# A change to a kernel

A Trainium2 kernel in Tile for eight cores. Each change is traced through the code before it is run; then its result is given, and at the end why.

## The inputs

From the reference program:

~~~python
D_MODEL = 1024
BATCH = 1
SEQ = 256
DEPTH = 2
GRID_W = 64
CTX_LEN = 256
HEAD_DIM = 64
ATTN_WIDTH = D_MODEL // 2
N_HEADS = ATTN_WIDTH // HEAD_DIM
N_KV_HEADS = N_HEADS // 4
GQA_GROUP = N_HEADS // N_KV_HEADS
KV_WIDTH = N_KV_HEADS * HEAD_DIM
ROPE_PAIRS = HEAD_DIM // 4
ROPE_THETA = 10000.0
Q_BLOCK = 128
ATTN_SCALE = HEAD_DIM ** -0.5
LRU_WIDTH = D_MODEL // 4
LRU_BLOCKS = 4
LRU_BLOCK = LRU_WIDTH // LRU_BLOCKS
LRU_CONV_W = 4
LRU_PAD = (2, 1)
LRU_C = 8.0
SC_WIDTH = D_MODEL // 4
SC_CONV_W = 3
SC_PAD = (1, 1)
MIX_WIDTH = ATTN_WIDTH + LRU_WIDTH + SC_WIDTH
IN_WIDTH = ATTN_WIDTH + 2 * KV_WIDTH + 2 * LRU_WIDTH + 3 * SC_WIDTH
D_FF = (8 * D_MODEL // 3 + 127) // 128 * 128
N_MOD = 9
EPS = 1e-6
kernel_name = 'hymba_style_diffusion_hybrid_block'
~~~

The reference program's inputs, by name, type and shape, before any split over the cores:

~~~text
x: bfloat16 [1, 256, 1024]
c: bfloat16 [1, 1024]
ctx: bfloat16 [1, 256, 1024]
c_ctx: bfloat16 [1024]
w_mod: bfloat16 [2, 1024, 9216]
b_mod: bfloat16 [2, 9216]
norm_g: bfloat16 [2, 3, 1024]
w_ffn_in: bfloat16 [2, 2, 1024, 5632]
w_ffn_out: bfloat16 [2, 2, 2816, 1024]
w_in: bfloat16 [2, 1024, 2048]
q_norm_g: bfloat16 [2, 64]
k_norm_g: bfloat16 [2, 64]
lru_conv_w: bfloat16 [2, 4, 256]
lru_conv_b: bfloat16 [2, 256]
lru_wa: bfloat16 [2, 2, 4, 64, 64]
lru_ba: bfloat16 [2, 2, 256]
lru_wx: bfloat16 [2, 2, 4, 64, 64]
lru_bx: bfloat16 [2, 2, 256]
lru_lambda: bfloat16 [2, 2, 256]
sc_conv_w: bfloat16 [2, 3, 256]
sc_conv_b: bfloat16 [2, 256]
grp_norm_g: bfloat16 [2, 1024]
w_out: bfloat16 [2, 1024, 1024]
final_norm_g: bfloat16 [1024]
~~~

## The kernel

This version passes the check below. Parts that the changes do not touch are left out, as marked.

~~~python
import math
import ml_dtypes
import numpy as np
from concourse import mybir
import concourse.bass as bass
from concourse.kernels.custom_comms.mesh import tile_mesh_einops_device
AF = mybir.ActivationFunctionType
OP = mybir.AluOpType
AX = mybir.AxisListType
BF = mybir.dt.bfloat16
F32 = mybir.dt.float32
F16 = mybir.dt.float16
# ... lines 13 to 15 left out
N = 256
HN = 128
DFF = 352
CH = ((0, 128), (128, 128), (256, 96))
TW = 131
MAGIC = 1597463007.0
# ... lines 22 to 53 left out
def kernel(tc, ins, outs):
    nc = tc.nc
    out = outs[0]
    ins = {k: v[tuple([slice(None)] * len(v.shape))] for k, v in ins.items()}
    pid = nc.partition_id()
    kvh = pid // 4
    odd = pid % 2
    oth32 = (pid // 2) * 64 + (1 - odd) * 32
# ... lines 62 to 68 stand in the diff
    I32 = mybir.dt.int32
    with tc.sbuf_pool(name="w", bufs=1) as wp, tc.sbuf_pool(name="c", bufs=1) as cp, \
# ... lines 71 to 78 stand in the diff
        other = bass.ds(oth32, 32)
        PA = cp.tile([40, 128], BF, name="PA")
        d(out=PA[0:8], in_=ins["c_ctx"].rearrange("(k p) -> k p", p=128))
# ... lines 82 to 120 stand in the diff
            cols = [(0, 64, pid * 64), (64, 64, kvh * 64 + 512), (128, 32, pid * 32 + 768), (160, 32, oth32 + 768),
# ... lines 122 to 178 stand in the diff
        load_win(1, 1)
        load_wout(1, 1)
        idf = fc[:, 0:128]
        permf = fc[:, 128:256]
        blkf = fc[:, 256:384]
        cosf = fc[:, 384:640]
        sinf = fc[:, 640:896]
        idb = bc[:, 0:128]
        cbm = bc[0:64, 128:256]
        gsel = bc[:, 256:260]
        oneb = bc[:, 260:261]
        idh = cp.tile([128, 128], F16, name="idh")
        id0 = cp.tile([128, 128], F32, name="id0")
        eps = cp.tile([128, 1], F32, name="eps")
# ... lines 193 to 198 stand in the diff
        def small(shape, dt=F32):
            return pS_.tile(shape, dt, name="s")
        def rsqrt(src, n, scale, tag):
# ... lines 202 to 213 stand in the diff
            for t in range(2):
                mm(ps[:, t * 128:(t + 1) * 128], y[:, t:t + 1].to_broadcast([128, 128]), id0[:], start=True, stop=True)
            rb = rbt[h][rbi[h] % 2]
            rbi[h] += 1
            act(rb[:, 0:N], ps[:], AF.Copy)
            return rb
# ... lines 220 to 226 stand in the diff
            return ps
        def mod_ag(ps, nt, tag):
            sb = sp.tile([128, nt * 2], F32, name=f"ms{tag}")
            V.tensor_copy(sb[:], ps[:, 0:nt, :].rearrange("p t v -> p (t v)"))
# ... lines 231 to 253 stand in the diff
            sq = sp.tile([128, N], BF, name=f"sq{h}")
            act(sq[:], xr[h][:], AF.Square)
            V.tensor_scalar(S[:, 0:HN].bitcast(F16), xr[h][:], gcol, None, OP.mult)
            if sh is None:
# ... lines 258 to 264 stand in the diff
            V.tensor_copy(S[:, HN + 1:TW], ps[:])
# ... lines 266 to 298 stand in the diff
                if j not in bank:
                    bank[j] = pO.tile([128, 2, N], F32, name="o")
                for q in range(2):
# ... lines 302 to 327 stand in the diff
            x2 = sp.tile([128, N], F32, name=f"xr{h}", bufs=2)
            V.scalar_tensor_tensor(x2[:], ps[:], gate[l][:, n, h:h + 1], xr[h][:], OP.mult, OP.add)
# ... lines 330 to 337 stand in the diff
            sd = cp.tile([128, 3, 32], BF, name=f"sd{l}")
            for j in range(3):
                V.tensor_scalar(sd[64:96, j, :], idb[64:96, 64:96], P[64:96, 8 + j:9 + j], None, OP.mult)
            pg = cp.tile([128, 128], F32, name=f"pg{l}")
            V.tensor_scalar(pg[:], permf, P[:, 0:1], None, OP.mult)
            cg = cp.tile([128, N], F32, name=f"cosg{l}")
# ... lines 344 to 358 stand in the diff
            act(t1[:, 2:3], t1[:, 1:2], AF.Exp, scale=-1.0)
            act(t1[:, 3:4], t1[:, 2:3], AF.Ln, bias=1.0)
            s8 = cp.tile([64, 2], F32, name=f"s8{l}")
# ... lines 362 to 373 stand in the diff
                ps = pa.tile([128, 258], F32, name="a")
                for k in range(8):
                    mm(ps[:], WM[:, k, i * 128:(i + 1) * 128], rhs(T, k), start=(k == 0), stop=(k == 7))
# ... lines 377 to 397 stand in the diff
            mm(pn[:], blkf, sq[:], start=True, stop=True)
            pgt = pO.tile([128, N], F32, name="o")
            mm(pgt[:], gw[l][64:128, :], uc[64:128], start=True, stop=True)
            rq = sp.tile([128, N], F32, name="rq")
            act(rq[:], pn[:], AF.Ln, bias=eps[:])
            act(rq[:], rq[:], AF.Exp, scale=-0.5)
            tg = sp.tile([128, N], F32, name="tg")
            act(tg[:], pgt[:], AF.Relu, bias=gb[:])
            act(tg[:], tg[:], AF.Exp, scale=-1.0, bias=cl[:])
# ... lines 407 to 413 stand in the diff
                if full:
                    V.tensor_scalar(qT[:], zn[0:64], P[0:64, 0:1], None, OP.mult)
                V.tensor_scalar(ksl, zn[64:128], P[64:128, 0:1], None, OP.mult)
            else:
                pp = small([128, N])
                mm(pp[:], pg[:], zn[:], start=True, stop=True)
                t1 = sp.tile([128, N], F32, name="rt1")
# ... lines 421 to 443 left out
            if full:
                pSs = []
                for t in range(2):
                    pS = pa.tile([128, 512], F32, name="a")
                    mm(pS[:, 0:nk * 128], qT[:, t * 128:(t + 1) * 128], kT[:, 0:nk * 128], start=True, stop=True)
                    pSs.append(pS)
                for t in range(2):
                    st = sp.tile([128, 4], F32, name="smx", bufs=2)
                    V.tensor_reduce(st[:, 0:1], pSs[t][:, 0:nk * 128], AX.X, OP.max)
                    V.tensor_scalar(st[:, 1:2], st[:, 0:1], -0.125, None, OP.mult)
                    pr = sp.tile([128, 512], F16, name="prob", bufs=2)
                    act(pr[:, 0:nk * 128], pSs[t][:, 0:nk * 128], AF.Exp, scale=0.125, bias=st[:, 1:2], accum_out=st[:, 2:3])
# ... lines 456 to 462 stand in the diff
            hf = sp.tile([32, N], F32, name="hf", bufs=2)
            hb = sp.tile([32, N], F32, name="hb", bufs=2)
            i0 = 0.0 if h == 0 else hst[l][0][:, N - 1:N]
            i1 = 0.0 if h == 0 else hst[l][1][:, 0:1]
            V.tensor_tensor_scan(hf[:], aa[0:32], xi[0:32], i0, OP.mult, OP.add)
            dgs = []
            for t in range(2 if full else 0):
                V.reciprocal(sts[t][:, 3:4], sts[t][:, 2:3])
                dg = sp.tile([128, 128], F16, name="dg", bufs=2)
                V.tensor_scalar(dg[:], idh[:], sts[t][:, 3:4], None, OP.mult)
                dgs.append(dg)
            V.tensor_tensor_scan(hb[:, ::-1], aa[32:64, ::-1], xi[32:64, ::-1], i1, OP.mult, OP.add)
# ... lines 475 to 480 stand in the diff
                for kt in range(nk):
                    mm(pT[:, kt, :], prs[t][:, kt * 128:(kt + 1) * 128], dgs[t][:], start=True, stop=True)
                pTs.append(pT)
            PTs = []
            for t in range(2):
                PT = sp.tile([128, 4, 128], F16, name="PT", bufs=2)
                if t == 0:
                    act(PT[:, 0:nk], pTs[t][:, 0:nk], AF.Copy)
                else:
                    V.tensor_copy(PT[:, 0:nk], pTs[t][:, 0:nk])
                PTs.append(PT)
            po = pO.tile([64, N], F32, name="o")
# ... lines 493 to 499 stand in the diff
            zg = Z[96:128]
            act(G, zg, AF.Square)
            k0 = 2.0 * math.sqrt(2.0 / math.pi)
            V.tensor_scalar(G, G, 0.044715 * k0, k0, OP.mult, OP.add)
            V.tensor_tensor(G, G, zg, OP.mult)
            act(G, G, AF.Relu, bias=cl[96:128])
            act(G, G, AF.Exp, scale=-1.0, bias=cl[96:128])
# ... lines 507 to 519 left out
            act(sqm[:], raw[:], AF.Square)
            M = sp.tile([128, HN + 8], F32, name=f"M{h}")
            V.tensor_scalar(M[:, 0:HN].bitcast(F16), raw[:], P[:, 12:13], None, OP.mult)
            ps = small([128, 2, 4])
            for t in range(2):
                mm(ps[:, t, :], sqm[:, t * 128:(t + 1) * 128], gsel, start=True, stop=True)
            V.tensor_copy(M[:, HN:HN + 8], ps[:].rearrange("p t g -> p (t g)"))
# ... lines 527 to 535 stand in the diff
            y = rsqrt(ss[:], 8, 1.0, "m")
            se = sp.tile([128, 2, 128], F32, name="sse")
            V.tensor_copy(se[:].rearrange("p t (g c) -> p (t g) c", g=4), y[:].unsqueeze(2).broadcast_to([128, 8, 32]))
            ps = small([128, N])
            for t in range(2):
# ... lines 541 to 547 stand in the diff
                V.tensor_tensor(mn[:, 2 * q:2 * q + 2], MT[:, 2 * q:2 * q + 2, 0:HN].bitcast(F16),
                                rm[:].unsqueeze(1).broadcast_to([128, 2, N]), OP.mult)
            for r in range(8):
                mm(po[:], wmo[l][:, r, :], mn[:, r], start=(r == 0), stop=(r == 7))
            x2 = sp.tile([128, N], F32, name=f"xr{h}", bufs=2)
# ... lines 553 to 656 stand in the diff
            rc = rsqrt(rs[:], 2, 1.0 / 1024, 1)
            for t in range(2):
                ps = pa.tile([128, 8, 128], F16, name="a")
                for r in range(8):
                    nc.tensor.transpose(ps[:, r, :], T[:, r, t * 64:(t + 1) * 64].bitcast(F16), idh[:])
                ob = sp.tile([128, 8, 128], BF, name="ob", bufs=2)
                V.tensor_scalar(ob[:, 0:4], ps[:, 0:4], rc[:, t:t + 1], None, OP.mult)
                act(ob[:, 4:8], ps[:, 4:8], AF.Copy, scale=rc[:, t:t + 1])
                nc.sync.dma_start(out=out[0, t * 128:(t + 1) * 128, :], in_=ob[:].rearrange("p r d -> p (r d)"))
~~~

## The check

Each version is built for the chip and then run in the instruction-level simulator with its race detector on. The run must end, and the outputs must be finite and agree with the reference within bounds. A version can fail by a data race, a semaphore race, a deadlock, NaN or inf, wrong values, a read of memory that it has not written, or a refusal by the build. The simulator fills memory that was never written with NaN and refuses most reads of bytes that still belong to an earlier tile. Tile gives a tile its slot at its first write; tiles of one tag take their slots in the order in which the code first writes them, while other ready work may be reordered; a deadlock over slots is found when the kernel is built.

## Change 1, to the kernel above

~~~diff
--- before.py
+++ after.py
@@ -62,7 +62,13 @@
     f32c, bfc = _consts()
     f32d = nc.inline_tensor(f32c, name="f32c")
     bfd = nc.inline_tensor(bfc.astype(ml_dtypes.bfloat16), name="bfc")
-    act = nc.scalar.activation
+    table = [None]
+    def act(out, in_, func, **kw):
+        need = {AF.Exp: "natural_log_exp_and_others", AF.Ln: "natural_log_exp_and_others", AF.Silu: "silu_and_others"}.get(func)
+        if need and need != table[0]:
+            nc.scalar.preload_act_table_set(need)
+            table[0] = need
+        return nc.scalar.activation(out, in_, func, **kw)
     V = nc.vector
     mm = nc.tensor.matmul
     ET = mybir.EngineType
@@ -71,8 +77,8 @@
             tc.sbuf_pool(name="s", bufs=1) as sp, \
             tc.psum_pool(name="pa", bufs=3) as pa, tc.psum_pool(name="po", bufs=3) as pO, \
             tc.psum_pool(name="ps", bufs=2) as pS_:
-        silu_set = lambda: nc.scalar.preload_act_table_set("silu_and_others")
-        exp_set = lambda: nc.scalar.preload_act_table_set("natural_log_exp_and_others")
+        nc.scalar.preload_act_table_set("silu_and_others")
+        table[0] = "silu_and_others"
         d = nc.scalar.dma_start
         e = nc.sync.dma_start
         own = bass.ds(pid * 32, 32)
@@ -82,39 +88,63 @@
         d(out=PA[8:16], in_=ins["c"][0].rearrange("(k p) -> k p", p=128))
         bc = cp.tile([128, 264], BF, name="bc")
         d(out=bc[:], in_=bfd[:])
-        d(out=PA[16:24], in_=ins["norm_g"][0, 0].rearrange("(k p) -> k p", p=128))
-        d(out=PA[24:40], in_=ins["b_mod"][0, 0:2048].rearrange("(k p) -> k p", p=128))
-        wmA = wp.tile([128, 8, 256], BF, name="wmA")
-        e(out=wmA[:], in_=ins["w_mod"][0].rearrange("(k p) n -> p k n", p=128)[:, :, bass.ds(pid * 256, 256)])
+        e(out=PA[16:24], in_=ins["norm_g"][0, 0].rearrange("(k p) -> k p", p=128))
+        e(out=PA[24:40], in_=ins["b_mod"][0, 0:2048].rearrange("(k p) -> k p", p=128))
+        wmA = wp.tile([128, 8, 256], BF, name="wm256")
+        wmv = [ins["w_mod"][l].rearrange("(k p) n -> p k n", p=128) for l in range(2)]
+        e(out=wmA[:], in_=wmv[0][:, :, bass.ds(pid * 256, 256)])
         xin = [cp.tile([128, 2, 1024], BF, name=f"xin{h}") for h in range(2)]
-        for h, nm in ((0, "ctx"), (1, "x")):
-            e(out=xin[h][:], in_=ins[nm][0].rearrange("(a p) n -> p a n", p=128))
-        win, wout, wmx, wmo = {}, {}, {}, {}
-        paced = []
-        def wload(out, in_, free=False):
-            i = e(out=out, in_=in_)
-            if not free:
-                if len(paced) >= 2:
-                    tc.add_manual_dep(i.ins, paced[-2].ins.name,
+        xsrc = [ins[nm][0].rearrange("(a p) n -> p a n", p=128) for nm in ("ctx", "x")]
+        e(out=xin[0][:], in_=xsrc[0])
+        win, wout, wmx, wmo, wmd = {}, {}, {}, {}, {}
+        queue = []
+        last = [None]
+        credit = [0.0]
+        def later(cost, out, in_):
+            queue.append((cost, out, in_, key[0]))
+        key = [None]
+        def ensure(k):
+            while any(q[3] == k for q in queue):
+                pump(0.2)
+        def pump(us):
+            credit[0] += us
+            while queue and credit[0] > 0:
+                cost, o, i_, _ = queue.pop(0)
+                credit[0] -= cost
+                i = e(out=o, in_=i_)
+                if last[0] is not None:
+                    tc.add_manual_dep(i.ins, last[0].ins.name,
                                       mybir.DependencyInfo(mybir.DependencyClass.Sync, mybir.DependencyReason.DATA),
                                       reason="pace")
-                paced.append(i)
-        def load_win(l, f, free=False):
+            if not queue:
+                credit[0] = 0.0
+        def load_win(l, f):
+            key[0] = ("win", l, f)
             a = wp.tile([128, 8, 704], BF, name="win", bufs=2)
             v = ins["w_ffn_in"][l, f].rearrange("(k p) n -> p k n", p=128)
             for q in range(4):
                 ks = slice(q * 2, q * 2 + 2)
                 for g in range(2):
-                    wload(a[:, ks, g * DFF:(g + 1) * DFF], v[:, ks, bass.ds(pid * DFF + 2816 * g, DFF)], free)
+                    later(0.55, a[:, ks, g * DFF:(g + 1) * DFF], v[:, ks, bass.ds(pid * DFF + 2816 * g, DFF)])
             win[l, f] = a
-        def load_wout(l, f, free=False):
+        def load_wout(l, f):
+            key[0] = ("wou", l, f)
             b = wp.tile([128, 3, 1024], BF, name="wou", bufs=2)
             o = ins["w_ffn_out"][l, f]
-            wload(b[:, 0, :], o[0:128], free)
-            wload(b[:, 1, :], o[128:256], free)
-            wload(b[0:96, 2, :], o[256:352], free)
+            later(0.75, b[:, 0, :], o[0:128])
+            later(0.75, b[:, 1, :], o[128:256])
+            later(0.6, b[0:96, 2, :], o[256:352])
             wout[l, f] = b
+        def load_mod(l, m0, m1, bufs):
+            key[0] = ("mod", l, m0)
+            n = (m1 - m0) * 128
+            t = wp.tile([128, 8, n], BF, name=f"wm{n}", bufs=bufs)
+            step = 4 if n < 700 else 2
+            for q in range(0, 8, step):
+                later(0.36 * n * step / 512, t[:, q:q + step, :], wmv[l][:, q:q + step, bass.ds(1024 * m0 + pid * n, n)])
+            wmd[l, m0] = t
         def load_mix(l):
+            key[0] = ("mix", l)
             a = wp.tile([128, 8, 384], BF, name=f"wmx{l}")
             b = wp.tile([128, 8, 128], BF, name=f"wmo{l}")
             v = ins["w_in"][l].rearrange("(k p) n -> p k n", p=128)
@@ -122,57 +152,61 @@
                     (192, 32, pid * 32 + 1536), (224, 32, pid * 32 + 1280),
                     (256, 64, kvh * 64 + 640), (320, 32, pid * 32 + 1792), (352, 32, pid * 32 + 1024)]
             for o, n, s in cols:
-                wload(a[:, :, o:o + n], v[:, :, bass.ds(s, n)])
+                later(0.5 if n == 32 else 0.75, a[:, :, o:o + n], v[:, :, bass.ds(s, n)])
             w = ins["w_out"][l]
-            wload(b[0:64], w[0:512].rearrange("(r p) n -> p r n", p=64))
-            wload(b[64:96], w[512:768].rearrange("(r p) n -> p r n", p=32))
-            wload(b[96:128], w[768:1024].rearrange("(r p) n -> p r n", p=32))
+            later(0.75, b[0:64], w[0:512].rearrange("(r p) n -> p r n", p=64))
+            later(0.4, b[64:96], w[512:768].rearrange("(r p) n -> p r n", p=32))
+            later(0.4, b[96:128], w[768:1024].rearrange("(r p) n -> p r n", p=32))
             wmx[l], wmo[l] = a, b
-        load_win(0, 0, True)
         PR = cp.tile([26, 2, 128], BF, name="PR")
         V.memset(PR[:], 0.0)
+        PM = cp.tile([13, 2, 128], BF, name="PM")
+        V.memset(PM[:], 0.0)
         do = bass.ds(pid * 128, 128)
-        e(out=PR[13:22], in_=ins["b_mod"].rearrange("l (m e) -> m l e", m=9)[:, :, do])
-        e(out=PR[22:25], in_=ins["norm_g"].rearrange("l n e -> n l e")[:, :, do])
-        e(out=PR[25:26, 0], in_=ins["final_norm_g"].unsqueeze(0)[:, do])
-        load_wout(0, 0, True)
-        wmB = wp.tile([128, 8, 1152], BF, name="wmB")
-        v = ins["w_mod"][0].rearrange("(k p) n -> p k n", p=128)
-        for q in range(4):
-            ks = slice(q * 2, q * 2 + 2)
-            wload(wmB[:, ks, 0:896], v[:, ks, bass.ds(2048 + pid * 896, 896)], True)
         fc = cp.tile([128, 896], F32, name="fc")
-        e(out=fc[:], in_=f32d[:])
-        e(out=PR[0:1, :, 0:64], in_=ins["q_norm_g"].unsqueeze(0))
-        e(out=PR[0:1, :, 64:128], in_=ins["k_norm_g"].unsqueeze(0))
-        e(out=PR[1:5, :, 0:32], in_=ins["lru_conv_w"].rearrange("l j c -> j l c")[:, :, own])
-        e(out=PR[1:5, :, 32:64], in_=ins["lru_conv_w"].rearrange("l j c -> j l c")[:, :, other])
-        for o in (0, 32, 64):
-            e(out=PR[5:6, :, o:o + 32], in_=ins["lru_conv_b"].unsqueeze(0)[:, :, own])
-        e(out=PR[5:6, :, 96:128], in_=ins["lru_conv_b"].unsqueeze(0)[:, :, other])
-        for l in range(2):
-            e(out=PR[6:7, l, 0:64].rearrange("a (d e) -> a d e", d=2), in_=ins["lru_ba"][l].unsqueeze(0)[:, :, own])
-            e(out=PR[6:7, l, 64:128].rearrange("a (d e) -> a d e", d=2), in_=ins["lru_bx"][l].unsqueeze(0)[:, :, own])
-            e(out=PR[7:8, l, 0:64].rearrange("a (d e) -> a d e", d=2), in_=ins["lru_lambda"][l].unsqueeze(0)[:, :, own])
-        e(out=PR[8:11, :, 64:96], in_=ins["sc_conv_w"].rearrange("l j c -> j l c")[:, :, own])
-        e(out=PR[11:12, :, 96:128], in_=ins["sc_conv_b"].unsqueeze(0)[:, :, own])
-        e(out=PR[12:13, :, 0:64], in_=ins["grp_norm_g"].unsqueeze(0)[:, :, bass.ds(pid * 64, 64)])
-        e(out=PR[12:13, :, 64:96], in_=ins["grp_norm_g"].unsqueeze(0)[:, :, bass.ds(pid * 32 + 512, 32)])
-        e(out=PR[12:13, :, 96:128], in_=ins["grp_norm_g"].unsqueeze(0)[:, :, bass.ds(pid * 32 + 768, 32)])
         gw = [cp.tile([128, 128], BF, name=f"gw{l}") for l in range(2)]
         ocol = bass.ds(odd * 32, 32)
+        def p(k, out, in_):
+            key[0] = k
+            later(0.4, out, in_)
+        load_win(0, 0)
+        key[0] = "x1"
+        later(1.6, xin[1][:], xsrc[1])
+        load_mod(0, 2, 5, 1)
+        p("pr", PR[13:22], ins["b_mod"].rearrange("l (m e) -> m l e", m=9)[:, :, do])
+        p("pr", PR[22:25], ins["norm_g"].rearrange("l n e -> n l e")[:, :, do])
+        p("pr", PR[25:26, 0], ins["final_norm_g"].unsqueeze(0)[:, do])
+        load_wout(0, 0)
+        key[0] = "par"
+        later(1.4, fc[:], f32d[:])
+        p("par", PM[0:1, :, 0:64], ins["q_norm_g"].unsqueeze(0))
+        p("par", PM[0:1, :, 64:128], ins["k_norm_g"].unsqueeze(0))
+        p("par", PM[1:5, :, 0:32], ins["lru_conv_w"].rearrange("l j c -> j l c")[:, :, own])
+        p("par", PM[1:5, :, 32:64], ins["lru_conv_w"].rearrange("l j c -> j l c")[:, :, other])
+        for o in (0, 32, 64):
+            p("par", PM[5:6, :, o:o + 32], ins["lru_conv_b"].unsqueeze(0)[:, :, own])
+        p("par", PM[5:6, :, 96:128], ins["lru_conv_b"].unsqueeze(0)[:, :, other])
+        for l in range(2):
+            p("par", PM[6:7, l, 0:64].rearrange("a (d e) -> a d e", d=2), ins["lru_ba"][l].unsqueeze(0)[:, :, own])
+            p("par", PM[6:7, l, 64:128].rearrange("a (d e) -> a d e", d=2), ins["lru_bx"][l].unsqueeze(0)[:, :, own])
+            p("par", PM[7:8, l, 0:64].rearrange("a (d e) -> a d e", d=2), ins["lru_lambda"][l].unsqueeze(0)[:, :, own])
+        p("par", PM[8:11, :, 64:96], ins["sc_conv_w"].rearrange("l j c -> j l c")[:, :, own])
+        p("par", PM[11:12, :, 96:128], ins["sc_conv_b"].unsqueeze(0)[:, :, own])
+        p("par", PM[12:13, :, 0:64], ins["grp_norm_g"].unsqueeze(0)[:, :, bass.ds(pid * 64, 64)])
+        p("par", PM[12:13, :, 64:96], ins["grp_norm_g"].unsqueeze(0)[:, :, bass.ds(pid * 32 + 512, 32)])
+        p("par", PM[12:13, :, 96:128], ins["grp_norm_g"].unsqueeze(0)[:, :, bass.ds(pid * 32 + 768, 32)])
         for l in range(2):
             for o, nm in ((0, "lru_wa"), (64, "lru_wx")):
                 w = ins[nm][l].rearrange("d b k e -> (b k) d e")
                 for p0, rows in ((64, own), (96, other)):
-                    e(out=gw[l][p0:p0 + 32, o:o + 64].rearrange("p (d e) -> p d e", d=2), in_=w[rows, :, ocol])
+                    p("par", gw[l][p0:p0 + 32, o:o + 64].rearrange("p (d e) -> p d e", d=2), w[rows, :, ocol])
         load_mix(0)
+        load_mod(0, 5, 9, 1)
         load_win(0, 1)
         load_wout(0, 1)
-        wmod1 = wp.tile([128, 8, 1152], BF, name="wmB")
-        v = ins["w_mod"][1].rearrange("(k p) n -> p k n", p=128)
-        for q in range(8):
-            wload(wmod1[:, q, :], v[:, q, bass.ds(pid * 1152, 1152)])
+        load_mod(1, 0, 3, 1)
+        load_mod(1, 3, 7, 1)
+        load_mod(1, 7, 9, 1)
         load_win(1, 0)
         load_wout(1, 0)
         load_mix(1)
@@ -193,6 +227,7 @@
         tiny = cp.tile([128, 1], F32, name="tiny")
         cl = cp.tile([128, 1], F32, name="cl")
         PC = cp.tile([128, 2, 26], F32, name="PC")
+        PX = cp.tile([128, 2, 13], F32, name="PX")
         PCA = cp.tile([128, 40], F32, name="PCA")
         rbt = [[cp.tile([128, 258], F32, name=f"rb{h}{i}") for i in range(2)] for h in range(2)]
         rbi = [0, 0]
@@ -202,12 +237,16 @@
             v = sp.tile([128, n], F32, name=f"nv{tag}")
             y = sp.tile([128, n], F32, name=f"ny{tag}")
             a = sp.tile([128, n], F32, name=f"na{tag}")
-            V.tensor_scalar(v[:], src, scale, 1e-6, OP.mult, OP.add)
-            V.tensor_scalar(y[:].bitcast(I32), v[:].bitcast(I32), -0.5, MAGIC, OP.mult, OP.add)
-            for _ in range(3):
-                V.tensor_tensor(a[:], y[:], y[:], OP.mult)
-                V.scalar_tensor_tensor(a[:], a[:], -0.5, v[:], OP.mult, OP.mult)
-                V.scalar_tensor_tensor(y[:], a[:], 1.5, y[:], OP.add, OP.mult)
+            V.tensor_scalar(v[:], src, 0.5 * scale, 0.5e-6, OP.mult, OP.add)
+            V.tensor_scalar(y[:].bitcast(I32), v[:].bitcast(I32), -0.5, MAGIC - 4194304.0, OP.mult, OP.add)
+            for _ in range(2):
+                if n == 2:
+                    for t in range(2):
+                        V.scalar_tensor_tensor(a[:, t:t + 1], y[:, t:t + 1], v[:, t:t + 1], y[:, t:t + 1], OP.mult, OP.mult)
+                else:
+                    V.tensor_tensor(a[:], y[:], y[:], OP.mult)
+                    V.tensor_tensor(a[:], a[:], v[:], OP.mult)
+                V.scalar_tensor_tensor(y[:], a[:], 1.5, y[:], OP.subtract, OP.mult)
             return y
         def bcast_rows(h, y):
             ps = small([128, N])
@@ -220,7 +259,7 @@
         xr = [None, None]
         gpr, gate, shs = {}, {}, {}
         def mod_mm(w, nt):
-            ps = pO.tile([128, 72, 2], F32, name="o")
+            ps = pS_.tile([128, 72, 2], F32, name="s")
             for j in range(nt):
                 for k in range(8):
                     mm(ps[:, j, :], w[:, k, j * 128:(j + 1) * 128], c2[:, k, :], start=(k == 0), stop=(k == 7))
@@ -231,23 +270,24 @@
             G = sp.tile([128, 8, nt * 2], F32, name=f"mg{tag}")
             tile_mesh_einops_device(tc, G[:], sb[:], repeat="R p f -> S p R f", replica_groups=G8, stream=2)
             return G
-        def mod_fin(l, G, nt, m0):
-            md = sp.tile([128, 9, 2], F32, name=f"md{l}")
+        for l in range(2):
+            gpr[l] = cp.tile([128, 3, 2], F32, name=f"gpr{l}")
+            gate[l] = cp.tile([128, 3, 2], F32, name=f"gate{l}")
+            shs[l] = cp.tile([128, 3, 2, 2], F16, name=f"shs{l}")
+        def mod_fin(l, G, m0, m1):
+            k = m1 - m0
+            md = sp.tile([128, k, 2], F32, name=f"md{m0}")
             gv = G[:].rearrange("p r f -> p (r f)").rearrange("p (m r v) -> p m r v", r=8, v=2)
-            V.tensor_copy(md[:, m0:9].unsqueeze(2), gv[:, :, bass.ds(pid, 1), :])
-            V.tensor_tensor(md[:, m0:9], md[:, m0:9], PC[:, l, 13 + m0:22].unsqueeze(2).broadcast_to([128, 9 - m0, 2]), OP.add)
-            mdj = md[:].rearrange("p (n k) v -> p n k v", k=3)
-            n0 = 1 if m0 else 0
-            g = cp.tile([128, 3, 2], F32, name=f"gpr{l}")
-            V.tensor_scalar(g[:, n0:3], mdj[:, n0:3, 1, :], 1.0, None, OP.add)
-            V.tensor_tensor(g[:, n0:3], g[:, n0:3], PC[:, l, 22 + n0:25].unsqueeze(2).broadcast_to([128, 3 - n0, 2]), OP.mult)
-            gt = cp.tile([128, 3, 2], F32, name=f"gate{l}")
-            V.tensor_scalar(gt[:], mdj[:, :, 2, :], 0.5, None, OP.mult)
-            V.tensor_copy(gt[:, 1, :], mdj[:, 1, 2, :])
-            s = cp.tile([128, 3, 2, 2], F16, name=f"shs{l}")
-            V.memset(s[:], 0.0)
-            V.tensor_copy(s[:, n0:3, :, 0], mdj[:, n0:3, 0, :])
-            gpr[l], gate[l], shs[l] = g, gt, s
+            V.tensor_copy(md[:].unsqueeze(2), gv[:, :, bass.ds(pid, 1), :])
+            V.tensor_tensor(md[:], md[:], PC[:, l, 13 + m0:13 + m1].unsqueeze(2).broadcast_to([128, k, 2]), OP.add)
+            for m in range(m0, m1):
+                n = m // 3
+                if m % 3 == 0:
+                    V.tensor_copy(shs[l][:, n, :, 0], md[:, m - m0])
+                elif m % 3 == 1:
+                    V.tensor_scalar(gpr[l][:, n], md[:, m - m0], 1.0, PC[:, l, 22 + n:23 + n], OP.add, OP.mult)
+                else:
+                    V.tensor_scalar(gate[l][:, n], md[:, m - m0], 1.0 if n == 1 else 0.5, None, OP.mult)
         Tb = [None, None]
         def norm_send(h, gcol, sh):
             S = sp.tile([128, TW], F32, name=f"S{h}", bufs=2)
@@ -258,7 +298,7 @@
                 V.memset(S[:, HN:HN + 1], 0.0)
             else:
                 V.tensor_copy(S[:, HN:HN + 1].bitcast(F16), sh)
-            yield
+            yield 1.0, 1.9
             ps = small([128, 2])
             for t in range(2):
                 mm(ps[:, t:t + 1], sq[:, t * 128:(t + 1) * 128], oneb, start=True, stop=True)
@@ -266,33 +306,50 @@
             T = sp.tile([128, 8, TW], F32, name=f"T{h}", bufs=2)
             tile_mesh_einops_device(tc, T[:], S[:], repeat="R p f -> S p R f", replica_groups=G8, stream=h)
             Tb[h] = T
-        def rstd_bcast(h, T):
+            yield 0.1, 2.7
+        def rstd(h, T):
             ssum = sp.tile([128, 2], F32, name=f"ssum{h}")
             V.tensor_reduce(ssum[:], T[:, :, HN + 1:TW].rearrange("p r t -> p t r"), AX.X, OP.add)
-            return bcast_rows(h, rsqrt(ssum[:], 2, 1.0 / 1024, h))
+            return rsqrt(ssum[:], 2, 1.0 / 1024, h)
         rx = [None, None]
         def rhs(T, k):
             return T[:, k, 0:HN + 1].bitcast(F16)
-        def ffn(l, f, h, rb=None):
+        def ffn(l, f, h, rb=None, mid=None):
+            ensure(("win", l, f))
             W, WO = win[l, f], wout[l, f]
             T = Tb[h]
             hid = sp.tile([128, 3, N], F16, name=f"hid{h}")
-            for c, (o, m) in enumerate(CH):
-                z = []
+            def imm(c, g):
+                o, m = CH[c]
+                ps = pa.tile([128, 258], F32, name="a")
+                for k in range(8):
+                    last[0] = mm(ps[0:m], W[:, k, g * DFF + o:g * DFF + o + m], rhs(T, k), start=(k == 0), stop=(k == 7))
+                return ps
+            z, sg = {}, {}
+            def ev(c, g, ps):
+                m = CH[c][1]
+                zz = sp.tile([128, 258], F32, name=f"z{g}", bufs=2)
+                V.tensor_tensor(zz[0:m], ps[0:m], rb[0:m], OP.mult)
+                z[c, g] = zz
+                if g == 0:
+                    sg[c] = sp.tile([128, N], F32, name="sg", bufs=2)
+                    act(sg[c][0:m], zz[0:m, 0:N], AF.Silu, bias=zz[0:m, N:N + 1])
+                else:
+                    V.scalar_tensor_tensor(hid[0:m, c], zz[0:m, 0:N], zz[0:m, N:N + 1], sg[c][0:m], OP.add, OP.mult)
+            y = rstd(h, T) if rb is None else None
+            p0 = imm(0, 0)
+            yield 1.05, 1.05
+            p1 = imm(0, 1)
+            if rb is None:
+                rb = bcast_rows(h, y)
+            ev(0, 0, p0)
+            ev(0, 1, p1)
+            yield 1.05, 1.05
+            for c in (1, 2):
                 for g in range(2):
-                    ps = pa.tile([128, 258], F32, name="a")
-                    for k in range(8):
-                        mm(ps[0:m], W[:, k, g * DFF + o:g * DFF + o + m], rhs(T, k), start=(k == 0), stop=(k == 7))
-                    if rb is None:
-                        rb = rstd_bcast(h, T)
-                    zz = sp.tile([128, 258], F32, name=f"z{g}", bufs=2)
-                    V.tensor_tensor(zz[0:m], ps[0:m], rb[0:m], OP.mult)
-                    z.append(zz)
-                    if g == 0:
-                        sg = sp.tile([128, N], F32, name="sg", bufs=2)
-                        act(sg[0:m], zz[0:m, 0:N], AF.Silu, bias=zz[0:m, N:N + 1])
-                V.scalar_tensor_tensor(hid[0:m, c], z[1][0:m, 0:N], z[1][0:m, N:N + 1], sg[0:m], OP.add, OP.mult)
-                yield
+                    ev(c, g, imm(c, g))
+                    yield 1.05, 1.05
+            ensure(("wou", l, f))
             pt = sp.tile([128, 8, N], F16, name=f"pt{h}")
             bank = {}
             def omm(j, cs):
@@ -302,26 +359,27 @@
                     dd = (2 * j + q) * 128
                     for c in cs:
                         o, m = CH[c]
-                        mm(bank[j][:, q, :], WO[0:m, c, dd:dd + 128], hid[0:m, c], start=(c == 0), stop=(c == 2))
+                        last[0] = mm(bank[j][:, q, :], WO[0:m, c, dd:dd + 128], hid[0:m, c], start=(c == 0 and q == 0), stop=(c == 2 and q == 1))
             def oev(j):
                 if j % 2 == 0:
                     act(pt[:, 2 * j:2 * j + 2, :], bank[j][:], AF.Copy)
                 else:
                     V.tensor_copy(pt[:, 2 * j:2 * j + 2, :], bank[j][:])
-            omm(0, (0, 1, 2))
-            oev(0)
-            omm(1, (0, 1, 2))
-            oev(1)
-            yield
-            omm(2, (0, 1, 2))
-            oev(2)
+            for j in range(3):
+                omm(j, (0, 1))
+            yield 1.6, 1.6
+            if mid is not None:
+                mid()
+            for j in range(3):
+                omm(j, (2,))
+                oev(j)
+            yield 0.8, 0.8
             omm(3, (0, 1, 2))
             oev(3)
             rx[h] = sp.tile([128, 8, N], F16, name=f"rx{h}")
             tile_mesh_einops_device(tc, rx[h][:], pt[:], rearrange="R P S F -> S P R F", replica_groups=G8, stream=h)
-        def post(l, n, h, gcol, sh, skip=1):
-            for _ in range(skip):
-                yield
+            yield 0.8, 3.6
+        def post(l, n, h, gcol, sh):
             ps = small([128, N])
             for r in range(8):
                 mm(ps[:], idh[:], rx[h][:, r, :], start=(r == 0), stop=(r == 7))
@@ -330,8 +388,9 @@
             xr[h] = x2
             yield from norm_send(h, gcol, sh)
         mc = {}
+        s8s = {}
         def mix_consts(l):
-            P = PC[:, l, :]
+            P = PX[:, l, :]
             cd = cp.tile([64, 4, 128], BF, name=f"cd{l}")
             for j in range(4):
                 V.tensor_scalar(cd[:, j, :], cbm, P[0:64, 1 + j:2 + j], None, OP.mult)
@@ -344,15 +403,10 @@
             V.tensor_scalar(cg[:], cosf, P[:, 0:1], None, OP.mult)
             gb = cp.tile([128, 1], F32, name=f"gb{l}")
             V.tensor_scalar(gb[:], P[:, 6:7], CL, None, OP.add)
-            ub = [cp.tile([128, N + 3], F16, name=f"ub{l}{h}") for h in range(2)]
-            tb = [cp.tile([128, N + 2], F16, name=f"tb{l}{h}") for h in range(2)]
-            for h in range(2):
-                nc.gpsimd.memset(ub[h][:], 0.0)
-                nc.gpsimd.memset(tb[h][:], 0.0)
-            mc[l] = [cd, sd, pg, cg, None, gb, ub, tb,
+            mc[l] = [cd, sd, pg, cg, gb,
                      cp.tile([64, 512], F16, name=f"kT{l}"), cp.tile([128, 4, 64], F16, name=f"v{l}")]
         def lam_consts(l):
-            lam = PC[0:64, l, 7:8]
+            lam = PX[0:64, l, 7:8]
             t1 = sp.tile([64, 4], F32, name="lamt")
             act(t1[:, 0:1], lam, AF.Relu, scale=-1.0)
             act(t1[:, 1:2], lam, AF.Abs)
@@ -362,12 +416,15 @@
             V.tensor_tensor(t1[:, 0:1], t1[:, 0:1], t1[:, 3:4], OP.add)
             V.tensor_scalar(s8[:, 0:1], t1[:, 0:1], -8.0, None, OP.mult)
             V.tensor_scalar(s8[:, 1:2], t1[:, 0:1], -16.0, None, OP.mult)
-            mc[l][4] = s8
+            s8s[l] = s8
         hst = {}
+        ub = [cp.tile([128, N + 3], F16, name=f"ub{h}") for h in range(2)]
+        tb = [cp.tile([128, N + 2], F16, name=f"tb{h}") for h in range(2)]
         MTb = [None, None]
         def mixer(l, h, full):
-            P = PC[:, l, :]
-            cd, sd, pg, cosg, s8, gb, ub, tb, kT, vs = mc[l]
+            P = PX[:, l, :]
+            cd, sd, pg, cosg, gb, kT, vs = mc[l]
+            s8 = s8s[l]
             T = Tb[h]
             WM = wmx[l]
             def inproj(i):
@@ -377,21 +434,25 @@
                 return ps
             z = [sp.tile([128, 258], F32, name=f"z{i}", bufs=2) for i in range(3)]
             bias = [t[:, N:N + 1] for t in z]
+            ensure(("mix", l))
+            y = rstd(h, T)
             pB = inproj(1)
-            rb = rstd_bcast(h, T)
+            yield 1.0, 1.0
+            pA = inproj(0)
+            rb = bcast_rows(h, y)
             V.tensor_tensor(z[1][:], pB[:], rb[:], OP.mult)
-            pA = inproj(0)
             V.tensor_tensor(z[0][:], pA[:], rb[:], OP.mult)
+            yield 1.0, 1.0
             U = ub[h]
             act(U[:, 2:N + 2], z[1][:, 0:N], AF.Identity, bias=bias[1])
             sq = sp.tile([128, N], F32, name="sqA")
             act(sq[:], z[0][:, 0:N], AF.Square, bias=bias[0])
+            pC = inproj(2)
             pc = pO.tile([128, N], F32, name="o")
             for j in range(4):
                 mm(pc[:], cd[:, j, :], U[0:64, j:j + N], start=(j == 0), stop=(j == 3))
-            pC = inproj(2)
             V.tensor_tensor(z[2][:], pC[:], rb[:], OP.mult)
-            yield
+            yield 1.0, 1.2
             uc = sp.tile([128, N], F16, name="uc")
             act(uc[64:128], pc[64:128], AF.Identity, bias=P[64:128, 5:6])
             pn = small([128, N])
@@ -407,7 +468,7 @@
             zn = sp.tile([128, N], F32, name="zn")
             V.scalar_tensor_tensor(zn[:], z[0][:, 0:N], bias[0], rq[:], OP.add, OP.mult)
             act(tg[:], tg[:], AF.Ln, bias=1.0)
-            yield
+            yield 2.2, 2.4
             qT = sp.tile([64, N], F16, name="qT", bufs=2)
             ksl = kT[:, h * N:(h + 1) * N]
             if h == 0:
@@ -456,7 +517,7 @@
                     prs.append(pr)
                     sts.append(st)
             V.tensor_copy(vs[:, 2 * h:2 * h + 2, :], pv[:])
-            yield
+            yield 3.0, 3.5
             xi = sp.tile([64, N], F32, name="xi")
             V.tensor_tensor(xi[:], a2[:], ii[:], OP.mult)
             V.scalar_tensor_tensor(xi[:], pc[0:64], P[0:64, 5:6], xi[:], OP.add, OP.mult)
@@ -475,6 +536,7 @@
             hst[l] = (hf, hb)
             if not full:
                 return
+            yield 1.0, 1.0
             pTs = []
             for t in range(2):
                 pT = pO.tile([128, 4, 128], F32, name="o")
@@ -493,7 +555,7 @@
             for t in range(2):
                 for kt in range(nk):
                     mm(po[:, t * 128:(t + 1) * 128], vs[:, kt, :], PTs[t][:, kt, :], start=(kt == 0), stop=(kt == nk - 1))
-            yield
+            yield 1.0, 1.2
             raw = sp.tile([128, N], F32, name="raw", bufs=2)
             gq = sp.tile([128, N], F32, name="gq")
             G = gq[96:128]
@@ -527,9 +589,8 @@
             MT = sp.tile([128, 8, HN + 8], F32, name=f"MT{h}")
             tile_mesh_einops_device(tc, MT[:], M[:], repeat="R p f -> S p R f", replica_groups=G8, stream=h)
             MTb[h] = MT
-        def mix_out(l, h, gcol, sh, skip=1):
-            for _ in range(skip):
-                yield
+            yield 3.0, 6.0
+        def mix_out(l, h, gcol, sh):
             MT = MTb[h]
             ss = sp.tile([128, 8], F32, name="ssm")
             V.tensor_reduce(ss[:], MT[:, :, HN:HN + 8].rearrange("p r m -> p m r"), AX.X, OP.add)
@@ -541,7 +602,7 @@
                 mm(ps[:, t * 128:(t + 1) * 128], se[:, t], id0[:], start=True, stop=True)
             rm = sp.tile([128, N], F16, name="rmx")
             act(rm[:], ps[:], AF.Copy)
-            yield
+            yield 0.5, 2.0
             mn = sp.tile([128, 8, N], F16, name="mixn")
             po = small([128, N])
             for q in range(4):
@@ -553,104 +614,149 @@
             V.scalar_tensor_tensor(x2[:], po[:], gate[l][:, 1, h:h + 1], xr[h][:], OP.mult, OP.add)
             xr[h] = x2
             yield from norm_send(h, gcol, sh)
-        def run(main, *sides):
-            sides = [s for s in sides if s is not None]
-            for _ in main:
-                for s in sides:
-                    next(s, None)
-            for s in sides:
-                for _ in s:
-                    pass
-        with tc.manual_schedule(engines={ET.PE, ET.Activation, ET.DVE, ET.Pool}):
-            silu_set()
+        def startup():
             V.memset(eps[:], 1e-6)
             V.memset(tiny[:], 1e-18)
             V.memset(cl[:], CL)
             for h in range(2):
                 for i in range(2):
                     nc.gpsimd.memset(rbt[h][i][:], 1.0)
+                nc.gpsimd.memset(ub[h][:], 0.0)
+                nc.gpsimd.memset(tb[h][:], 0.0)
+                V.memset(shs[h][:], 0.0)
             ps = small([128, 16], BF)
             nc.tensor.transpose(ps[:], PA[0:16, :], idb[0:16, 0:16])
+            act(c2[:].rearrange("p k v -> p v k"), ps[:].rearrange("p (v k) -> p v k", v=2), AF.Silu)
+            V.tensor_copy(id0[:], idb)
+            V.tensor_copy(idh[:], idb)
+            psA = mod_mm(wmA, 2)
+            pump(1.2)
+            GA = mod_ag(psA, 2, "A")
+            return GA
+        def xprep(h, tag):
+            pool = pO if tag == "o" else pa
+            banks = []
+            for q in range(2):
+                t = pool.tile([128, 4, N], BF, name=tag)
+                for k in range(4):
+                    for a in range(2):
+                        kk = 4 * q + k
+                        nc.tensor.transpose(t[:, k, a * 128:(a + 1) * 128], xin[h][:, a, kk * 128:(kk + 1) * 128], idb)
+                banks.append(t)
+            ss = sp.tile([128, 2], F32, name=f"ssum{h}")
+            junk = sp.tile([128, 1024], BF, name="junk")
+            for t in range(2):
+                act(junk[:], xin[h][:, t, :], AF.Square, accum_out=ss[:, t:t + 1])
+            y = rsqrt(ss[:], 2, 1.0 / 1024, h)
+            t = small([128, N], BF)
+            for a in range(2):
+                nc.tensor.transpose(t[:, a * 128:(a + 1) * 128], xin[h][:, a, bass.ds(pid * 128, 128)], idb)
+            rb = bcast_rows(h, y)
+            xr[h] = sp.tile([128, N], F32, name=f"xr{h}", bufs=2)
+            V.tensor_copy(xr[h][:], t[:])
+            return banks, rb
+        def xfin(h, banks, fg, fs):
+            T = sp.tile([128, 8, TW], F32, name=f"T{h}", bufs=2)
+            shv = T[:, :, HN:HN + 1].bitcast(F16)
+            for k in range(8):
+                src = banks[k // 4][:, k % 4, :]
+                if k % 2 == 0:
+                    V.tensor_scalar(T[:, k, 0:HN].bitcast(F16), src, fg[:, k, h:h + 1], None, OP.mult)
+                else:
+                    act(T[:, k, 0:HN].bitcast(F16), src, AF.Copy, scale=fg[:, k, h:h + 1])
+            V.tensor_copy(shv[:, :, 0:1], fs[:, :, h:h + 1])
+            V.memset(shv[:, :, 1:2], 0.0)
+            Tb[h] = T
+        def modB():
+            ensure(("mod", 0, 2))
+            ensure("pr")
+            for l in range(2):
+                t = small([128, 26], BF)
+                nc.tensor.transpose(t[:], PR[:, l, :], idb[0:26, 0:26])
+                V.tensor_copy(PC[:, l, :], t[:])
+            mod_fin(0, mod_ag(mod_mm(wmd[0, 2], 3), 3, "B"), 2, 5)
+        def mods(l, m0, m1):
+            ensure(("mod", l, m0))
+            G = mod_ag(mod_mm(wmd[l, m0], m1 - m0), m1 - m0, f"{m0}")
+            yield 1.0, 3.0
+            mod_fin(l, G, m0, m1)
+            yield 0.5, 0.5
+        def mcols():
+            ensure("par")
+            for l in range(2):
+                t = small([128, 13], BF)
+                nc.tensor.transpose(t[:], PM[:, l, :], idb[0:13, 0:13])
+                V.tensor_copy(PX[:, l, :], t[:])
+        def mconsts():
+            mcols()
+            mix_consts(0)
+        def nrm(l, n, h):
+            return gpr[l][:, n, h:h + 1], shs[l][:, n, h]
+        def stream0(rb):
+            yield from ffn(0, 0, 0, rb, modB)
+            yield from post(0, 0, 0, *nrm(0, 1, 0))
+            for l in range(2):
+                lam_consts(l)
+            yield from mixer(0, 0, True)
+            yield from mix_out(0, 0, *nrm(0, 2, 0))
+            yield from ffn(0, 1, 0)
+            yield from post(0, 2, 0, *nrm(1, 0, 0))
+            yield from ffn(1, 0, 0)
+            yield from post(1, 0, 0, *nrm(1, 1, 0))
+            yield from mixer(1, 0, False)
+        def stream1(GA, fg, fs):
+            ensure("x1")
+            banks, rb = xprep(1, "a")
+            xfin(1, banks, fg, fs)
+            yield 1.5, 5.0
+            yield from ffn(0, 0, 1, rb, mconsts)
+            yield from post(0, 0, 1, *nrm(0, 1, 1))
+            yield from mods(0, 5, 9)
+            yield from mixer(0, 1, True)
+            yield from mods(1, 0, 3)
+            yield from mods(1, 3, 7)
+            yield from mods(1, 7, 9)
+            yield from mix_out(0, 1, *nrm(0, 2, 1))
+            yield from ffn(0, 1, 1)
+            mix_consts(1)
+            yield from post(0, 2, 1, *nrm(1, 0, 1))
+            yield from ffn(1, 0, 1)
+            yield from post(1, 0, 1, *nrm(1, 1, 1))
+            yield from mixer(1, 1, True)
+            yield from mix_out(1, 1, *nrm(1, 2, 1))
+            yield from ffn(1, 1, 1)
+            yield from post(1, 2, 1, PC[:, 0, 25:26], None)
+        with tc.manual_schedule(engines={ET.PE, ET.Activation, ET.DVE, ET.Pool}):
             c2 = cp.tile([128, 8, 2], F16, name="c2")
-            act(c2[:].rearrange("p k v -> p v k"), ps[:].rearrange("p (v k) -> p v k", v=2), AF.Silu)
-            psA = mod_mm(wmA, 2)
-            GA = mod_ag(psA, 2, "A")
+            GA = startup()
+            pump(4.5)
             ps = small([128, 40], BF)
             nc.tensor.transpose(ps[:], PA[:], idb[0:40, 0:40])
             V.tensor_copy(PCA[:], ps[:])
-            V.tensor_copy(id0[:], idb)
-            V.tensor_copy(idh[:], idb)
-            ys = []
-            for h in range(2):
-                ss = sp.tile([128, 2], F32, name=f"ssum{h}")
-                junk = sp.tile([128, 1024], BF, name="junk")
-                for t in range(2):
-                    act(junk[:], xin[h][:, t, :], AF.Square, accum_out=ss[:, t:t + 1])
-                ys.append(rsqrt(ss[:], 2, 1.0 / 1024, h))
-            rb0 = [bcast_rows(h, ys[h]) for h in range(2)]
-            for h in range(2):
-                t = small([128, N], BF)
-                for a in range(2):
-                    nc.tensor.transpose(t[:, a * 128:(a + 1) * 128], xin[h][:, a, bass.ds(pid * 128, 128)], idb)
-                xr[h] = sp.tile([128, N], F32, name=f"xr{h}", bufs=2)
-                V.tensor_copy(xr[h][:], t[:])
+            banks, rb = xprep(0, "o")
             gA = GA[:].rearrange("p r (t v) -> p (r t) v", v=2)
             fg = sp.tile([128, 8, 2], F32, name="fg")
             fs = sp.tile([128, 8, 2], F32, name="fs")
             V.tensor_tensor(fg[:], gA[:, 8:16], PCA[:, 32:40].unsqueeze(2).broadcast_to([128, 8, 2]), OP.add)
             V.scalar_tensor_tensor(fg[:], fg[:], 1.0, PCA[:, 16:24].unsqueeze(2).broadcast_to([128, 8, 2]), OP.add, OP.mult)
             V.tensor_tensor(fs[:], gA[:, 0:8], PCA[:, 24:32].unsqueeze(2).broadcast_to([128, 8, 2]), OP.add)
-            for h in range(2):
-                T = sp.tile([128, 8, TW], F32, name=f"T{h}", bufs=2)
-                shv = T[:, :, HN:HN + 1].bitcast(F16)
-                V.tensor_copy(shv[:, :, 0:1], fs[:, :, h:h + 1])
-                V.memset(shv[:, :, 1:2], 0.0)
-                for k in range(8):
-                    t = pa.tile([128, N], BF, name="a")
-                    for a in range(2):
-                        nc.tensor.transpose(t[:, a * 128:(a + 1) * 128], xin[h][:, a, k * 128:(k + 1) * 128], idb)
-                    if k % 2 == 0:
-                        V.tensor_scalar(T[:, k, 0:HN].bitcast(F16), t[:], fg[:, k, h:h + 1], None, OP.mult)
-                    else:
-                        act(T[:, k, 0:HN].bitcast(F16), t[:], AF.Copy, scale=fg[:, k, h:h + 1])
-                Tb[h] = T
-            def mods0():
-                yield
-                yield
-                yield
-                for l in range(2):
-                    t = small([128, 26], BF)
-                    nc.tensor.transpose(t[:], PR[:, l, :], idb[0:26, 0:26])
-                    V.tensor_copy(PC[:, l, :], t[:])
-                mod_fin(0, mod_ag(mod_mm(wmB, 7), 7, "B"), 7, 2)
-            def mconsts():
-                for l in range(2):
-                    mix_consts(l)
-                    yield
-            def mods1():
-                yield
-                mod_fin(1, mod_ag(mod_mm(wmod1, 9), 9, "1"), 9, 0)
-            def nrm(l, n, h):
-                return gpr[l][:, n, h:h + 1], shs[l][:, n, h]
-            run(ffn(0, 0, 0, rb0[0]), mods0())
-            run(ffn(0, 0, 1, rb0[1]), post(0, 0, 0, *nrm(0, 1, 0)), mconsts())
-            exp_set()
-            for l in range(2):
-                lam_consts(l)
-            run(mixer(0, 0, True), post(0, 0, 1, *nrm(0, 1, 1)))
-            run(mixer(0, 1, True), mix_out(0, 0, *nrm(0, 2, 0)), mods1())
-            silu_set()
-            run(ffn(0, 1, 0), mix_out(0, 1, *nrm(0, 2, 1), skip=0))
-            run(ffn(0, 1, 1), post(0, 2, 0, *nrm(1, 0, 0)))
-            run(ffn(1, 0, 0), post(0, 2, 1, *nrm(1, 0, 1)))
-            run(ffn(1, 0, 1), post(1, 0, 0, *nrm(1, 1, 0)))
-            exp_set()
-            run(mixer(1, 0, False), post(1, 0, 1, *nrm(1, 1, 1)))
-            run(mixer(1, 1, True))
-            silu_set()
-            run(mix_out(1, 1, *nrm(1, 2, 1)))
-            run(ffn(1, 1, 1))
-            run(post(1, 2, 1, PC[:, 0, 25:26], None))
+            xfin(0, banks, fg, fs)
+            pump(6.0)
+            gens = [stream0(rb), stream1(GA, fg, fs)]
+            ready = [0.0, 3.0]
+            clock = 0.0
+            while any(g is not None for g in gens):
+                s = min((i for i in range(2) if gens[i] is not None), key=lambda i: ready[i])
+                t = max(clock, ready[s])
+                try:
+                    busy, lat = next(gens[s])
+                except StopIteration:
+                    gens[s] = None
+                    continue
+                pump(0.7 * (t + busy - clock))
+                clock = t + busy
+                ready[s] = t + lat
+            pump(100.0)
             T = Tb[1]
             rs = sp.tile([128, 2], F32, name="rs")
             V.tensor_reduce(rs[:], T[:, :, HN + 1:TW].rearrange("p r t -> p t r"), AX.X, OP.add)
~~~

### Trace

1. Hunks in order:
   - `act` becomes a wrapper that tracks the loaded table.
   - Loads move into a paced `queue` (`later`/`pump`/`ensure`). `wmB` becomes tags wm384 and wm512, and wm256 is shared with `wmA`.
   - `PM`/`PX` (13 rows) take rows 0..12 of `PR`/`PC`.
   - `rsqrt` uses two iterations.
   - `mod_mm` moves to tag "s". `gpr`, `gate` and `shs` are pre-created and `mod_fin` takes m0..m1.
   - `ffn` is split, and its output matmul holds three "o" banks across a yield.
   - `ub`/`tb` become per h instead of per layer.
   - `mixer`, `post` and `mix_out` yield (busy, lat).
   - `run` is replaced by a clock over two generators.

2. Is `rsqrt` still right? v is half the old value, so its bit pattern is lower by 2^23. Times -0.5 that adds 4194304, and `MAGIC - 4194304.0` removes it. Each trip gives y·(a−1.5), with a = y·y·v, which flips the sign. `range(2)` flips twice, so y ends positive. For n=2 the scalar operand is `v[:, t:t + 1]`, a legal [P,1]. Two Newton steps leave about 5e-6 relative error. Closed.

3. Does the split accumulation lose partial sums? The bank is [128,2,256] fp32, exactly 2 KiB. The one start is `start=(c == 0 and q == 0)`. The Trainium skill's PSUM page says first_mm clears the written bits of the whole bank, and a later matmul without it overwrites where the bit is clear. So q=1, c=0 overwrites, q=1, c=1 adds, and c=2 adds to both after the yield. A start at q=1 would only have cleared q=0's bits. No other write to the bank lies between, because the slot is held. Values are right.

4. Can the three held "o" banks deadlock? PE is in program order. If the other stream first-writes an "o" tile between `omm(j, (0, 1))` and `omm(j, (2,))`, PE stops for ever; if it holds `pc` when three are wanted, PE can stop for ever. The clock must be run by hand. F1..F9 are the `ffn` segments, P1–P2 `post`, M1..M8 `mixer`, O1–O3 `mix_out`, D1–D2 `mods`.
   - s0 runs F1–F3 to 3.15, s1 prepares x to 4.65, s0 runs F4–F6 to 7.8 and F7 to 9.4. s1 F1 follows (tag "a" only), then s0 F8 at 10.45. Safe.
   - s1 F7 at 18.4 is followed by its own F8 at 20.0 and F9 at 20.8. s0 M1 comes at 21.6.
   - s0 M3 at 23.6 opens `pc`, and M6 at 32 reads it last. Between come s1 P1, P2 and D1, which use "s".
   - s1 M1 is at 37.5, M3 at 39.5, M6 at 47.7 and M7 at 48.7. s0 runs only O1–O3 between.

5. At 49.9 both are ready: 44.2+3.0+2.7 against 44.2+3.5+1.0+1.2. 2.7 and 1.2 differ by 1.5, a grid multiple, so the rounding is equal and `min` takes s0. s0 F1 runs, s1 M8 at 50.95, s0 F2–F4 to 57.1, s1 D1, s0 F5–F6, s1 D2, s0 F7 at 60.7, s1 D1 at 62.3 ("s"), s0 F8 at 63.3. Safe.
   In ffn(1,0,0), s0 F7 at 82.05 is followed by s1 F4 at 83.65 ("a") and s0 F8 at 84.7. s1 F7 at 88.4 and F8 at 90.0 are adjacent. No "o" conflict.

6. Is `mc[1]` present when s0 starts `mixer(1, 0, False)`? `mix_consts(1)` sits in s1 after F9. s0 P1 is at 90.8, s1 F9 at 91.8, s0 P2 at 92.7, so r1 = 90.8+1.0+3.6 and r0 = 90.8+1.9+2.7, both 95.4 on paper. On equality s0 would run first and the lookup would fail.
   Doubles there have spacing 2^-46. 2^46 ends in 4, so 1.9, 2.7 and 3.6 leave fractions .6, .8 and .4. r0 rounds up twice (+.6) and r1 rounds down (−.4). r1 is one spacing lower, so s1 goes first and `mix_consts(1)` precedes the read. Closed, narrowly.

7. The rest: s0 M1 at 96.4, M3 at 98.5, M4 at 99.7, s1 F1 at 101.9, s0 M5 at 102.95, s1 F2 at 105.95. Then s0 finishes with the scans and `hst[1]`. s1's F7 comes after that. In F2 one z0 and one z1 join the mixer's, within `bufs=2`. "a" holds at most F1's one bank beside the single tiles used by the other stream. No visible "s" tile is kept across a yield. M7 uses two `pT` and `po`, three "o", with `pc` already read.

8. Who writes each new read?
   - `PX`, `mc[0]` and `gw`: `mconsts` in s1 F8 at 20.0, after `ensure("par")`, before s0's `lam_consts` at 21.6.
   - `gpr[0]` n=1 and `gate[0]` n=0: `modB` at 10.45, before P1 at 16.25.
   - `gate[0]` n=1 and the n=2 values: D2 at 34, before O2 at 43.2.
   - `nrm(1, 0)`: D2 at 60.2, before 67.7. `nrm(1, 1)`: D2 at 65.3, before 90.8.
   - Weights: `ensure` precedes each first matmul. The `shs` second halves are cleared in `startup`.
   - `ub`/`tb` borders are cleared in `startup`. The printed write, `U[:, 2:N + 2]`, leaves them zero for layer 1. The `tb` write is in left-out lines.

9. Is `mod_fin` indexed right? Core r loads columns 1024·m0 + r·n, so its chunk t is r·k+t. The view `(m r v)` reads chunk m·8+pid, which is modulation m on the core's channels. PC columns reach 21 for biases and 24 for norms, with 25 final. `PM` row 12 is P's last column. The 13-wide bf16 transpose has an odd count; the PSUM page says this only zeroes the half-word after it, inside the padded bank and unread.

10. Can the loads block each other? Each tag's second tile lies later in the queue than everything needed to release the first. For win(1,1), emitted near clock 65, the release is s1's F6 at 87.35; only wou(1,1) and the final store lie behind it. The manual dependency points at an earlier matmul. wm256, wm384 and wm512 have had their old reads before reuse. SBUF shrinks: 18432 bytes of wmB become 14336, and two `ub`/`tb` sets go.

11. Is a table wrong anywhere? The wrapper preloads on each switch in emission order, and Activation is manually scheduled, so interleaved Silu and Exp each see their own set. Square, Copy, Relu and Abs leave the table as it is; the ScalarE page says cheap functions such as relu, copy and abs appear in every set.

12. Weighing: no fault was found. The riskiest point is the read of `mc[1]` at 95.4, closed by the rounding in step 6. Next are the three "o" banks, closed by the traced clock. What remains open is the left-out mixer lines. The forecast is a pass.

Verdict before the run: it passes the check (chance of passing: 76 in 100).

### Result

The version passed the check.

## Why change 1 passed

A near version read memory that it had not written, or went out of bounds:

~~~text
concourse.bass_interp.WorkerFailure: Worker process crashed during simulation: 1 (exit code 1), 2 (exit code 1), 4 (exit code 1), 5 (exit code 1), 6 (exit code 1), 7 (exit code 1), 8 (exit code 1)
Worker 1 raised RuntimeError: Attempt to read data for sbuf tensor wmx0_142 (id: 19) accessed memory that's partially uninitialized
(The other workers' errors are in this exception's `raised`, and on stderr.)
~~~

From that version to this one (the hunks that bear on the fault; 10 others are left out):

~~~diff
--- before.py
+++ after.py
@@ -102,9 +102,13 @@
         credit = [0.0]
         def later(cost, out, in_):
-            queue.append((cost, out, in_))
+            queue.append((cost, out, in_, key[0]))
+        key = [None]
+        def ensure(k):
+            while any(q[3] == k for q in queue):
+                pump(0.2)
         def pump(us):
             credit[0] += us
             while queue and credit[0] > 0:
-                cost, o, i_ = queue.pop(0)
+                cost, o, i_, _ = queue.pop(0)
                 credit[0] -= cost
                 i = e(out=o, in_=i_)
@@ -138,4 +145,5 @@
             wmd[l, m0] = t
         def load_mix(l):
+            key[0] = ("mix", l)
             a = wp.tile([128, 8, 384], BF, name=f"wmx{l}")
             b = wp.tile([128, 8, 128], BF, name=f"wmo{l}")
@@ -422,4 +435,5 @@
             z = [sp.tile([128, 258], F32, name=f"z{i}", bufs=2) for i in range(3)]
             bias = [t[:, N:N + 1] for t in z]
+            ensure(("mix", l))
             y = rstd(h, T)
             pB = inproj(1)
~~~

The deciding rule comes from the code: `later` only appends to `queue`, and a load exists as an instruction only once `pump` has popped it. A read emitted before that has no dependence on that load and, unless something wrote them earlier (as the memsets of `PR` and `PM` do), finds its bytes unwritten.

The riskiest place is the first mixer. By the printed costs, `load_mix(0)` spans cumulative cost 23.66 to 30.46. The pumps give 1.2 + 4.5 + 6.0 before the loop and 0.7 per unit of clock. At M1 (clock 21.6) that is 26.82, and at M3 (23.6) it is 28.22. The `wmx0` piece for columns 352:384 starts only at 28.41, so without help `inproj(2)` would read it before it is emitted.

`ensure(("mix", l))` keeps pumping until no entry with that key is left, so every piece is emitted before `pB = inproj(1)`.

The near version lacks that line and the keys set in `load_mix`. Its message, `wmx0_142` "partially uninitialized", fits this: some column blocks loaded, some not. The counts above are those of the passing version; the near version's costs and pumps are not all printed. That `inproj(2)` was the reading instruction is likely; the message names only the tensor. The other `ensure` calls guard the remaining weights and parameters in the same way.

On a chip. No chip run of this version is shown, and a pass in the simulator leaves that open.

The trace in hindsight. The forecast was right. No step's conclusion is false, but step 7 undercounts tag "a": the mixer keeps `pB` across its first yield and then holds `pB` and `pA` together, and `pSs` and the banks of `xprep(1, "a")` are also pairs. By the traced clock none of these meets F1's held bank, so the three slots still suffice.

Step 8 decides it: "`ensure` precedes each first matmul". It gives no credit count; the count above shows the call is needed for `wmx0`.

Steps 4 to 6 recount correctly: the `mc[1]` tie at 95.4 does split by one spacing, with the second stream first, and the pass agrees with that order and with no "o" deadlock. Step 10's 18432 and 14336 bytes also recount.

Step 7 and the `tb` clause of step 8 rest partly on left-out mixer lines; the pass settles the `tb` clause for the simulator only. In step 11, Square's place in every set is not stated by the skill pages.

To carry over. When loads are moved into a queue that emits them by a modelled clock, compare each load's cumulative cost with the credit at its first reader, and look for a call before that reader that forces the load out.
